# A change to a kernel

A Trainium2 kernel in raw Bass. Each change is traced through the code before it is run; then its result is given, and at the end why.

## The inputs

From the reference program:

~~~python
D_MODEL = 1024
BATCH = 1
SEQ = 256
DEPTH = 2
MEM_LEN = 256
BRANCH_WIDTH = D_MODEL // 2
N_BRANCH = 4
RWKV_HEAD_DIM = 64
RWKV_HEADS = BRANCH_WIDTH // RWKV_HEAD_DIM
RWKV_LORA = 64
RWKV_GN_EPS = 64e-5
MLA_NOPE = 64
MLA_ROPE = 32
MLA_V = 64
MLA_HEADS = BRANCH_WIDTH // MLA_V
MLA_Q_LORA = 3 * D_MODEL // 8
MLA_KV_LORA = D_MODEL // 4
ROPE_THETA = 10000.0
Q_BLOCK = 128
CONV_KERNEL = 31
XATTN_HEADS = 4
XATTN_HEAD_DIM = BRANCH_WIDTH // XATTN_HEADS
DEEPNORM_ALPHA = (2.0 * DEPTH) ** 0.25
DEEPNORM_BETA = (8.0 * DEPTH) ** -0.25
LN_EPS = 1e-5
RMS_EPS = 1e-6
MASK_VALUE = -1e30
RWKV_SHIFT_COLS = 3 * BRANCH_WIDTH + 2 * RWKV_LORA
SPLIT_SIZES = (
    RWKV_SHIFT_COLS, BRANCH_WIDTH,
    MLA_Q_LORA, MLA_KV_LORA, MLA_ROPE, BRANCH_WIDTH,
    2 * BRANCH_WIDTH, BRANCH_WIDTH,
    BRANCH_WIDTH, BRANCH_WIDTH,
    N_BRANCH * D_MODEL,
)
SPLIT_POINTS = tuple(int(s) for s in np.cumsum(SPLIT_SIZES)[:-1])
IN_COLS = int(sum(SPLIT_SIZES))
CTX_LEN = 256
def setup_inputs(seed=0):
    out = dict(first_inputs(seed))
    for name, value in second_inputs(seed + 1).items():
        if name != "x":
            out[name + "_2"] = value
    return out
def setup_inputs(seed=0):
    import zlib
    import numpy as np
    out = dict(_drawn_inputs(seed))
    spreads = {}
    factors = {'mem': 6.805,
     'b_gate': 8.0,
     'rwkv_w2': 8.0,
     'rwkv_a0': 8.0,
     'rwkv_a2': 2.935,
     'rwkv_k_k': 8.0,
     'rwkv_k_a': 8.0,
     'rwkv_lnx_g': 8.0,
     'rwkv_lnx_b': 8.0,
     'mla_q_norm': 8.0,
     'mla_w_uq': 4.362,
     'mla_kv_norm': 8.0,
     'mla_w_ukv': 3.08,
     'conv_b': 8.0,
     'conv_ln_g': 8.0,
     'conv_ln_b': 8.0,
     'xattn_w_mem_kv': 6.552,
     'b_mod_2': 2.957,
     'g_pre_2': 8.0,
     'g_post_2': 8.0,
     'na_rpb_2': 8.0,
     'swa_sink_2': 8.0}
    for name, (base, spread) in spreads.items():
        noise = np.random.default_rng([zlib.crc32(name.encode()), seed]).standard_normal(out[name].shape)
        drawn = base * np.exp(spread * noise) if base else spread * noise
        out[name] = __import__('jax').numpy.asarray(drawn.astype(out[name].dtype))
    for name, factor in factors.items():
        out[name] = (out[name] * factor).astype(out[name].dtype)
    return out
~~~

## The kernel

This version passes the check below. Parts that the changes do not touch are left out, as marked.

~~~python
import math
from contextlib import ExitStack
import numpy as np
import concourse.bass as bass
from concourse import mybir
F32 = mybir.dt.float32
F32R = mybir.dt.float32r
I32 = mybir.dt.int32
ALU = mybir.AluOpType
ACT = mybir.ActivationFunctionType
AX = mybir.AxisListType
P = 128
D = 1024
KD = D // P
T = 256
NT = T // P
DEPTH = 2
W = 512
KW = W // P
# ... lines 20 to 22 left out
PAN = 2048
RING = 4
PANELS1 = 96
MODS = 18
PAIRS = MODS // 2
MERGE_ORDER = (4, 5, 2, 3, 6, 7, 0, 1)
PANEL, USE, TURNS = {}, {}, [0, 0]
# ... lines 30 to 34 left out
        USE[name] = (bank, TURNS[bank])
        TURNS[bank] += 1
def stream_of_a_layer():
    at = [0]
    def one(name):
        turn(at[0], name)
        at[0] = 1 - at[0]
# ... lines 42 to 62 left out
        at[0] = 1 - at[0]
# ... lines 64 to 137 left out
NCON = _at
# ... lines 139 to 176 left out
def first_model(nc, io, x_tok, mod, early, out=None):
    with ExitStack() as ctx:
        def sb(name, shape, dt=F32):
            return ctx.enter_context(nc.sbuf_tensor("m1_" + name, shape, dt))
        con = early["con"]
        ring = sb("ring", [P, RING, PAN])
        hT = sb("hT", [P, N_UNITS, T])
        with ExitStack() as place:
            xF = place.enter_context(nc.sbuf_tensor("m1_xF", [P, KD, T], F32))
        xT = sb("xT", [P, KD, T], F32R)
# ... lines 187 to 193 stand in the diff
        sinb = sb("sinb", [P, T])
# ... lines 195 to 206 stand in the diff
            return wk(at, n).rearrange("p (u t) -> p u t", t=T)
        def c(name, n=P):
            return con[:, CON[name]:CON[name] + n]
        def v(name, i=0, rows=slice(0, P)):
            return vec[rows, VEC1[name] + i:VEC1[name] + i + 1]
# ... lines 212 to 242 left out
        def mats(at, n, step=1):
# ... lines 244 to 261 left out
        slot = [s["slot0"], s["slot1"], s["slot2"], s["slot3"]]
        pow_ps, pow_dve, pow_act = ([s[n + "0"], s[n + "1"]] for n in ("pow_ps", "pow_dve", "pow_act"))
        bank_free = [s["bank_free0"], s["bank_free1"]]
# ... lines 265 to 268 left out
        def _(sp):
# ... lines 270 to 277 left out
            sp.dma_start(ring[:, 2, :], io["panels1"][2, :, :]).then_inc(slot[2], 16)
            sp.dma_start(ring[:, 3, :], io["panels1"][3, :, :]).then_inc(slot[3], 16)
            sp.dma_start(cin[:, :, :].rearrange("p k s -> p (k s)"), io["c"]).then_inc(s["c_in"], 16)
            sp.dma_start(early["vec"][:, :], io["vec2"]).then_inc(early["loaded"], 16)
            def panels(g0, g1):
                with sp.Fori(g0, g1) as g:
                    for p in range(RING):
                        sp.wait_ge(s["panel_used"], (g - 1) * RING + p + 1)
                        sp.dma_start(ring[:, p, :], io["panels1"][bass.ds(g * RING + p, 1), :, :]
                                     .rearrange("o p n -> p (o n)")).then_inc(slot[p], 16)
            panels(1, PANELS1 // RING)
            for n in range(PANELS1, PANELS1 + RING):
                sp.wait_ge(s["panel_used"], n - RING + 1)
                if n == PANELS1:
                    sp.dma_start(ring[:, 0, 0:PAN // 2], io["panels1"][n, :, 0:PAN // 2]).then_inc(s["first_in"], 16)
                    sp.dma_start(ring[:, 0, PAN // 2:], io["panels1"][n, :, PAN // 2:]).then_inc(slot[0], 16)
# ... lines 294 to 300 stand in the diff
                sp.wait_ge(s["out_st"], 16)
        @block.gpsimd
        def _(pool):
# ... lines 304 to 306 left out
            for l in range(DEPTH):
                for c_ in range(SPLITS):
                    pool.wait_ge(s["high_in"], l * SPLITS + c_ + 1)
                    nc.gpsimd.tensor_tensor(ws[:, c_ % 3, 1, :], ring[:, PANEL[("in", c_)] % RING, :],
                                            ws[:, c_ % 3, 0, :].bitcast(F32), ALU.subtract).then_inc(s["split_in"], 1)
                pool.wait_ge(s["panel_used"], l * PANELS1 + PANEL[("in", 23)] + 1)
                nc.gpsimd.tensor_tensor(xF[:, :, :], xT[:, :, :].bitcast(F32), xT_low[:, :, :].bitcast(F32), ALU.add)\
                    .then_inc(s["xF_in"], 1)
                pool.wait_ge(s["o_done"], 4 * l + 4)
                nc.gpsimd.tensor_tensor(idle, idle, idle, ALU.add)
# ... lines 317 to 322 stand in the diff
            def transpose(out, in_):
                return nc.tensor.transpose(out, in_, ident)
            for l in range(DEPTH):
                def panel(name):
                    n = PANEL[name]
                    pe.wait_ge(slot[n % RING], (l * (PANELS1 // RING) + n // RING + 1) * 16)
                    return ring[:, n % RING, :]
                def free(name):
                    b, k = USE[name]
                    pe.wait_ge(bank_free[b], l * TURNS[b] + k + 1)
# ... lines 333 to 397 left out
                out_ = free(("mem", 0))
# ... lines 399 to 586 left out
                for i in range(NT):
# ... lines 588 to 686 left out
                    def inputs(ch):
                        rows = halves[ch]
                        for h in range(HEADS):
                            at = slice(h * 64, (h + 1) * 64)
                            out_ = A(4 + ch)[64 * (h % 2):64 * (h % 2) + 64, (h // 2) * 64:(h // 2 + 1) * 64]
# ... lines 692 to 737 left out
                for n in range(4):
                    pe.wait_ge(s["merged"], 8 * l + (7 if n < 2 else 8))
                    w = panel(("out", n)).rearrange("p (k c) -> p k c", c=D)
                    for i in range(NT):
# ... lines 742 to 744 left out
                                          w[:, k, hf * 512:(hf + 1) * 512],
                                          start=(n == 0 and k == 0), stop=(n == 3 and k == 1))
# ... lines 747 to 752 stand in the diff
            act.sem_inc(bank_free[0], 1)
            act.sem_inc(bank_free[1], 1)
# ... lines 755 to 759 left out
            for l in range(DEPTH):
                def used(name):
                    act.wait_ge(s["panel_used"], l * PANELS1 + PANEL[name] + 1)
                def mod_rows(w):
                    used(("mod", 4 * w + 3))
                    b = USE[("row", w)][0]
                    a_(mrow[:, w % 2, :], bank[:, b, :], ACT.Copy).then_inc(bank_free[b], 1)
                def mod_columns(w):
                    act.wait_ge(s["mcol_ps"], l * PAIRS + w + 1)
                    b = USE[("col", w)][0]
                    a_(mod[:, bass.ds(l * 144 + 16 * w, 16)], bank[:, b, 0:16], ACT.Copy).then_inc(bank_free[b], 1)
                def gate(q, p):
# ... lines 772 to 776 left out
                    for u in range(2):
                        at = q * 4 + p * 2 + u
                        last = a_(sgate(t)[:, 2 * p + u, :], bank[:, b, u * T:(u + 1) * T], ACT.Tanh,
                                  bias=half_b[:, at:at + 1], scale=0.5)
# ... lines 781 to 784 left out
                def high(c_):
                    n = PANEL[("in", c_)]
                    act.wait_ge(slot[n % RING], (l * (PANELS1 // RING) + n // RING + 1) * 16)
                    a_(ws[:, c_ % 3, 0, :], ring[:, n % RING, :], ACT.Copy).then_inc(s["high_in"], 1)
                for n in range(2):
                    used(("mem", n))
                    a_(kmT[:, 2 * n:2 * n + 2, :], bank[:, n, :].rearrange("p (u t) -> p u t", t=T),
                       ACT.Copy).then_inc(bank_free[n], 1)
# ... lines 793 to 795 left out
                act.dma_start(vec[:, :], io["vec1"][bass.ds(l, 1), :, :].rearrange("o p n -> p (o n)")).then_inc(s["vec_in"], 16)
                act.dma_start(lora[:, :], io["lora"][bass.ds(l, 1), :, :].rearrange("o p n -> p (o n)")).then_inc(s["vec_in"], 16)
                for n in range(4):
                    act.wait_ge(s["xT_ps"], 4 * l + n + 1)
                    i, q = n // 2, n % 2
# ... lines 801 to 806 stand in the diff
                for n in range(24):
                    if n + 2 < 24:
                        high(n + 2)
                    used(("in", n))
                    units_in = 1 if n == U_L // 2 else 2
                    a_(hT[:, 2 * n:2 * n + units_in, :], bank[:, n % 2, 0:units_in * T].rearrange("p (u t) -> p u t", t=T),
                       ACT.Copy if n < 16 else ACT.Silu).then_inc(bank_free[n % 2], 1)
# ... lines 814 to 816 left out
                    if n == 6:
                        act.drain()
                        a_(lat_sq, hT[:, U_QL:U_QL + 5, :], ACT.Square).then_inc(s["lat_sq_in"], 1)
# ... lines 820 to 851 left out
                for a in range(4):
# ... lines 853 to 855 left out
                    for h in range(nh):
# ... lines 857 to 862 left out
                        last = a_(prob[:, at], src, ACT.Exp, bias=small[:, h:h + 1], scale=sc,
                                  accum_out=small[:, 8 + h:9 + h])
# ... lines 865 to 912 left out
                for i in range(NT):
# ... lines 914 to 943 left out
                    a_(Y[:, i, :], A(3), ACT.Copy).then_inc(s["y_in"], 1)
# ... lines 945 to 947 left out
                a_(Ysq, Y[:, :, :].rearrange("p i c -> p (i c)"), ACT.Square).then_inc(s["ysq_in"], 1)
                act.wait_ge(s["ystd_req"], 2 * l + 2)
                a_(small[:, 48:64], small[:, 32:48], ACT.Sqrt, bias=eps_gn[:, :], scale=1.0 / 64).then_inc(s["ystd_in"], 1)
# ... lines 951 to 953 left out
                for k in range(KW):
                    last = a_(brT[:, k, :], A(4 + k // 2)[:, (k % 2) * T:(k % 2 + 1) * T], ACT.Identity,
                              bias=v("lnx_b", k), scale=v("lnx_g", k))
                last.then_inc(s["yaff_in"], 1)
                gate(1, 1)
# ... lines 959 to 964 stand in the diff
        def _(dve):
# ... lines 966 to 971 left out
            dve.sem_inc(s["layer_done"], 1)
            dve.wait_ge(s["loaded"], 32)
# ... lines 974 to 992 left out
            dve.sem_inc(s["ang_in"], 1)
            dve.wait_ge(s["trig_in"], 1)
# ... lines 995 to 1000 stand in the diff
                for n in range(4):
# ... lines 1002 to 1004 left out
                    V.tensor_tensor(xT_low[at], A(n).rearrange("p (k t) -> p k t", t=P), xT[at].bitcast(F32),
                                    ALU.subtract).then_inc(s["xT_split"], 1)
# ... lines 1007 to 1269 left out
                V.tensor_tensor(Y3, Y3, small[:, 32:48].unsqueeze(2).broadcast_to([P, 16, 64]), ALU.subtract).then_inc(s["ystd_req"], 1)
# ... lines 1271 to 1276 left out
                V.tensor_tensor(Y3, Y3, small[:, 48:64].unsqueeze(2).broadcast_to([P, 16, 64]), ALU.mult).then_inc(s["yn_in"], 1)
                dve.wait_ge(s["yaff_in"], l + 1)
                V.tensor_tensor(brT[:, 0:4, :], brT[:, 0:4, :], bv, ALU.add)
                dve.drain()
                V.tensor_tensor(brT[:, 0:4, :], brT[:, 0:4, :], hT[:, U_GR:U_GR + 4, :], ALU.mult)
                dve.drain()
# ... lines 1283 to 1288 stand in the diff
                        dve.wait_ge(s["out_ps"], l + 1)
                    else:
                        dve.wait_ge(s["panel_used"], l * PANELS1 + PANELS1)
                    for hf in range(2):
                        V.scalar_tensor_tensor(yln[:, i, hf * 512:(hf + 1) * 512], x_tok[:, i, hf * 512:(hf + 1) * 512],
# ... lines 1294 to 1330 left out
def layout_first(inp):
    panels = np.zeros((DEPTH * PANELS1, P, PAN), np.float32)
    vec = np.zeros((DEPTH, P, NVEC1), np.float32)
    lora = np.zeros((DEPTH, P, W), np.float32)
    rows = np.zeros((DEPTH, 2 * D), np.float32)
    splits = np.cumsum([1664, 512, 384, 256, 32, 512, 1024, 512, 512, 512])
    for l in range(DEPTH):
# ... lines 1338 to 1341 left out
        def place(name, panel):
# ... lines 1343 to 1377 left out
        rows[l] = np.concatenate([inp["ln_g"][l], inp["ln_b"][l]])
# ... lines 1379 to 1381 left out
def first_io(t):
    io = dict(t)
# ... lines 1384 to 1389 left out
T2 = 512
FF = 22
HS = 4
HD = 64
PANELS2 = 80
AT_W1A, AT_W2A, AT_IN, AT_V, AT_OUT, AT_W1B, AT_W2B = 0, 22, 33, 41, 43, 47, 69
F_AQ, F_BQ, F_BQS, F_FU, F_BKS, F_AK, F_BK = 0, 3, 6, 9, 11, 12, 15
# ... lines 1397 to 1400 left out
    CON2[_name] = _at
    _at += _n
# ... lines 1403 to 1408 stand in the diff
        c[:, CON2[name]:CON2[name] + a.shape[1]] = a
    p = np.arange(P)
# ... lines 1411 to 1422 left out
    scale = 1.0 / math.sqrt(T * HD)
# ... lines 1424 to 1428 left out
    col = t % 64
    start = np.clip(col - 8, 0, 48)[:, None]
    put("columns", both(np.where((col[None, :] >= start) & (col[None, :] < start + 16), 0.0, -1e30)))
    return c
def second_model(nc, io, x_tok, mod, early, out):
    with ExitStack() as ctx:
        def sb(name, shape, dt=F32):
# ... lines 1436 to 1459 stand in the diff
        probT = y[:, 0:2, :].rearrange("p b (k q) -> p b k q", q=P)
        ab = y[:, 2:4, :].rearrange("p i (h c) -> p (i h) c", h=2)
        modv = mod[:, :].rearrange("p (l m k s) -> p l m k s", l=DEPTH, m=9, k=KD)
        eps = small[:, 60:61]
        def c(name, n=P, at=0):
            return con[:, CON2[name] + at:CON2[name] + at + n]
        def tok(i):
# ... lines 1467 to 1475 stand in the diff
                for l in range(DEPTH) for sub in range(3)]
        NEW_X = [sum(c[3] for c in SUBS[:e]) for e in range(len(SUBS) + 1)]
# ... lines 1478 to 1483 stand in the diff
        def first_panel(l, sub):
            return l * PANELS2 + (AT_W1A, AT_IN, AT_W1B)[sub]
        @block.sync
        def _(sp):
            def biases(l):
                for i in range(NT):
                    for half in range(2):
                        qr = 2 * i + half
                        for h in range(6):
                            sp.dma_start(bias[64 * half:64 * half + 64, i, h, :].rearrange("p (r c) -> p r c", r=4),
                                         io["rpb"][l, h, 7 - qr:11 - qr, :, :].rearrange("r q c -> q r c"))\
                                .then_inc(s["bias_dma"], 16)
            def panels(g0, g1):
                with sp.Fori(g0, g1) as g:
                    for p in range(2):
# ... lines 1499 to 1506 stand in the diff
                g0, g1 = ((l - 1) * PANELS2) // 2, ((l - 1) * PANELS2 + AT_OUT + 5) // 2
                panels(max(g0, 1), g1)
                sp.wait_ge(s["mx_in"], 24 * l)
                biases(l)
            panels(g1, SHARED // 2 + 1)
            for n in range(SHARED // 2 * 2 + 2, DEPTH * PANELS2):
                sp.wait_ge(s["split_in"], n - 1)
                if n - 1 > SHARED:
                    sp.wait_ge(s["split_dve"], n - 1 - SHARED)
                sp.dma_start(ring[:, n % 2, :], io["panels2"][n, :, :]).then_inc(slot[n % 2], 16)
            for i in range(NT):
                sp.wait_ge(s["x_new"], NEW_X[-1] - NT + i + 1)
                sp.dma_start(out[0, i * P:(i + 1) * P, :], x_tok[:, i, :]).then_inc(s["out_st"], 16)
            sp.wait_ge(s["out_st"], 16 * NT)
        @block.gpsimd
        def _(pool):
# ... lines 1523 to 1525 left out
            def split(p):
                nc.gpsimd.tensor_scalar(ws[:, p, 0, :], ring[:, p, :], 1.0, 0.0, ALU.mult, ALU.add)
# ... lines 1528 to 1536 stand in the diff
                nc.gpsimd.tensor_tensor(gate, gate, gate, ALU.add)
                pool.drain()
            def split_half(p):
                nc.gpsimd.tensor_scalar(ws[:, p, 0, :], ring[:, p, :], 1.0, 0.0, ALU.mult, ALU.add).then_inc(s["high_in"], 1)
                pool.drain()
                nc.gpsimd.tensor_tensor(ws[:, p, 1, 0:PAN // 2], ring[:, p, 0:PAN // 2],
                                        ws[:, p, 0, 0:PAN // 2].bitcast(F32), ALU.subtract).then_inc(s["split_in"], 1)
# ... lines 1544 to 1548 left out
            def normalised(n):
                _, i, g = ITEMS[n]
                pool.wait_ge(s["rec_in"], n + 1)
# ... lines 1552 to 1595 left out
        def _(pe):
            mm = nc.tensor.matmul
            def parts(out, w, w_low, a, a_low, start, stop):
                mm(out, w, a, start=start, stop=False)
                mm(out, w, a_low, start=False, stop=False)
# ... lines 1601 to 1610 stand in the diff
            def gate_rows():
                pe.wait_ge(s["mods_in"], 1)
                pe.wait_ge(s["aT_split"], 2 * KD)
                nc.tensor.transpose(bank[0:DEPTH * 6 * KD, 4, 0:P], gg[:, :, :, :].rearrange("p e s k -> p (e s k)"), ident)\
                    .then_inc(s["gg_ps"], 1)
            def stream_of(e, b, b0, st, units, least):
                w = ws[:, b, :, :].rearrange("p h (u k c) -> p h u k c", u=2, k=KD)
# ... lines 1618 to 1624 stand in the diff
                return last
# ... lines 1626 to 1633 stand in the diff
                if not second:
                    last.then_inc(s["used"], 1)
                split(1)
                stream_of(e, b[1], 2, 0, (0,), KD)
                if two:
                    transposed(e, 1)
                last = stream_of(e, b[1], 2, 0, (1,), KD)
                if not second:
                    last.then_inc(s["used"], 1)
                else:
                    for p in range(2):
                        stream_of(e, b[p], 2 * p, 1, (0, 1), 0).then_inc(s["used"], 1)
# ... lines 1646 to 1732 left out
            for l in range(DEPTH):
# ... lines 1734 to 1766 left out
                def fourier(st):
                    for ch in range(2):
                        out_ = bank[:, 6 + st, ch * T:(ch + 1) * T]
# ... lines 1770 to 1859 left out
        def _(act):
            a_ = nc.scalar.activation
            def square_out(e, i, last_panel):
# ... lines 1863 to 1865 left out
                else:
                    act.wait_ge(s["used"], last_panel + 1)
                a_(y[:, i, :].rearrange("p (h c) -> p h c", h=2), bank[:, 2 * i:2 * i + 2, :], ACT.Square,
                   accum_out=small[:, 8 + i:9 + i])
                act.drain()
                a_(small[:, 12 + i:13 + i], small[:, 8 + i:9 + i], ACT.Sqrt, bias=eps, scale=1.0 / D).then_inc(s["ysd_in"], 1)
            def square_in(e, i):
                if e:
                    act.wait_ge(s["x_new"], NEW_X[e - 1] + i + 1)
                a_(y[:, i, :], tok(i), ACT.Square, accum_out=small[:, i:i + 1])
# ... lines 1876 to 1890 stand in the diff
                    a_(at, at, ACT.Identity, scale=gsc[:, 3 * l + sub, kk, st:st + 1], bias=modv[:, l, 3 * sub, kk, st:st + 1])
                act.drain()
# ... lines 1893 to 1903 stand in the diff
                if ins:
                    square_in(e, 0)
                if outs > NT:
                    square_out(e - 1, 2, last_panel)
                if ins:
# ... lines 1909 to 1966 left out
            for l in range(DEPTH):
# ... lines 1968 to 1971 left out
                for n in range(8):
# ... lines 1973 to 1975 left out
                    for u in range(2):
                        unit = 2 * n + u
                        tokens = T2 if full or unit >= F_AK else T
                        last = a_(fT[:, unit, 0:tokens], bank[:, 2 * (n % 2) + u, 0:tokens], ACT.Copy,
                                  scale=0.125 if unit < F_FU else 1.0)
# ... lines 1981 to 1992 left out
                def exps(n):
# ... lines 1994 to 1999 left out
                    for h in range(2):
                        last = a_(prob[:, n % 3, h * T2:h * T2 + keys], bank[:, 2 * (n % 2) + h, 0:keys], ACT.Exp,
                                  bias=small[:, m + h:m + h + 1], accum_out=small[:, m + 4 + h:m + 5 + h])
# ... lines 2003 to 2038 left out
        def _(dve):
            V = nc.vector
# ... lines 2041 to 2063 stand in the diff
                V.reciprocal(r, r)
                dve.drain()
# ... lines 2066 to 2078 left out
                V.scalar_tensor_tensor(out, out, small[:, 12 + i:13 + i], halves(rows[:, i // 2, :]), ALU.mult, ALU.mult)
            def added(i):
# ... lines 2081 to 2106 stand in the diff
                    added(i)
                for i in range(NT if ins else 0):
# ... lines 2109 to 2111 left out
                if ins:
# ... lines 2113 to 2254 left out
def layout_second(inp):
    panels = np.zeros((DEPTH * PANELS2, P, PAN), np.float32)
    vec = np.zeros((P, NVEC2), np.float32)
    rpb = np.zeros((DEPTH, 6, 15, 64, 64), np.float32)
    for l in range(DEPTH):
# ... lines 2260 to 2279 left out
        vec[:, VEC2["b_mod"] + 72 * l:VEC2["b_mod"] + 72 * (l + 1)] = columns(inp["b_mod_2"][l])
        vec[:, VEC2["sink"] + 6 * l:VEC2["sink"] + 6 * (l + 1)] = inp["swa_sink_2"][l][None, :]
    vec[:, 0:48] = columns(inp["g_pre_2"].reshape(-1))
    vec[:, 48:96] = columns(inp["g_post_2"].reshape(-1))
# ... lines 2284 to 2295 stand in the diff
    import concourse.bacc as bacc
    from concourse.bass_utils import run_bass_kernel_spmd
# ... lines 2298 to 2301 left out
    io = {name: nc.dram_tensor("in_" + name, a.shape, mybir.dt.from_np(a.dtype), kind="ExternalInput").ap()
# ... lines 2303 to 2307 left out
~~~

## The check

Each version is built for the chip and then run in the instruction-level simulator with its race detector on. The run must end, and the outputs must be finite and agree with the reference within bounds. A version can fail by a data race, a semaphore race, a deadlock, NaN or inf, wrong values, a read of memory that it has not written, or a refusal by the build. The simulator fills memory that was never written with NaN and refuses most reads of bytes that still belong to an earlier tile.

## Change 1, to the kernel above

~~~diff
--- before.py
+++ after.py
@@ -187,7 +187,6 @@
         cin = sb("cin", [P, KD, 2])
         cact = sb("cact", [P, KD, 34])
         memT = early["mem"][:, :].rearrange("p (k t) -> p k t", t=T)
-        brT = sb("brT", [P, 4 * KW, T])
         vec = sb("vec", [P, NVEC1])
         lora = sb("lora", [P, W])
         cosb = sb("cosb", [P, T])
@@ -195,12 +194,12 @@
         small = sb("small", [P, 192])
         half_b = sb("half_b", [P, 32])
         ext = sb("ext", [P, 14, T])
-        with ExitStack() as place:
-            work = place.enter_context(nc.sbuf_tensor("m1_work", [P, 73 * T], F32))
-        ws = sb("ws", [P, 3, 2, PAN], F32R)
-        xT_low = sb("xT_low", [P, KD, T], F32R)
-        sb("work_rest", [P, 17 * T])
-        bank = ctx.enter_context(nc.psum_tensor("m1_bank", [P, 8, 512], F32))
+        work, ws, xT_low, brT = (early[n] for n in ("work", "ws1", "xT_low", "brT"))
+        ring2, ws2, aT, aT_low, y_ctx = (early[n] for n in ("ring", "ws", "aT", "aT_low", "rows"))
+        gsc, gg, small2, vec2, s2 = (early[n] for n in ("gsc", "gg", "small", "vec", "s"))
+        ctx_tok = early["mem"][:, :].rearrange("p (i d) -> p i d", d=D)
+        modv = mod[:, :].rearrange("p (l m k s) -> p l m k s", l=DEPTH, m=9, k=KD)
+        bank = early["bank"]
         def wk(at, n):
             return work[:, at * T:(at + n) * T]
         def units(at, n):
@@ -294,7 +293,9 @@
                 else:
                     sp.dma_start(ring[:, n % RING, :], io["panels1"][n, :, :]).then_inc(slot[n % RING], 16)
             panels(PANELS1 // RING + 1, DEPTH * PANELS1 // RING)
-            sp.dma_start(early["mem"][:, :].rearrange("p (i d) -> p i d", d=D), io["ctx"]).then_inc(early["loaded"], 16)
+            sp.wait_ge(s["y_in"], NT * DEPTH)
+            for p in range(2):
+                sp.dma_start(ring2[:, p, :], io["panels2"][p, :, :]).then_inc(s2[f"slot{p}"], 16)
             if out is not None:
                 sp.wait_ge(s["layer_done"], DEPTH + 1)
                 sp.dma_start(out[0, :, :].rearrange("(i p) d -> p i d", p=P), x_tok[:, :, :]).then_inc(s["out_st"], 16)
@@ -317,6 +318,13 @@
                 pool.drain()
                 for rows, n in ((slice(0, 64), 1), (slice(0, 64), 3), (slice(64, 128), 0), (slice(64, 128), 2)):
                     nc.gpsimd.memset(AR[rows, :, :, n, :], 0.0).then_inc(s["zeros_in"], 1)
+            pool.drain()
+            for p in range(2):
+                pool.wait_ge(s2[f"slot{p}"], 16)
+                nc.gpsimd.tensor_scalar(ws2[:, p, 0, :], ring2[:, p, :], 1.0, 0.0, ALU.mult, ALU.add)
+                pool.drain()
+                nc.gpsimd.tensor_tensor(ws2[:, p, 1, :], ring2[:, p, :], ws2[:, p, 0, :].bitcast(F32), ALU.subtract)\
+                    .then_inc(s2["split_in"], 1)
         @block.tensor
         def _(pe):
             mm = nc.tensor.matmul
@@ -747,6 +755,26 @@
                         if n == 3 and i == 0:
                             last.then_inc(s["out_ps"], 1)
                     last.then_inc(s["panel_used"], 1)
+                    if n == 1 and l == DEPTH - 1:
+                        for b in range(2):
+                            pe.wait_ge(bank_free[b], DEPTH * TURNS[b] + 1)
+                        for i in range(NT):
+                            pe.wait_ge(s2["xn_in"], i + 1)
+                            for k in range(KD):
+                                last = transpose(bank[:, k // 2, (k % 2) * T + i * P:(k % 2) * T + (i + 1) * P],
+                                                 y_ctx[:, i, k * P:(k + 1) * P])
+                                if i == NT - 1 and k % 2:
+                                    last.then_inc(s2["xn_ps"], 1)
+            pe.wait_ge(s2["split_in"], 1)
+            w = ws2[:, 0, :, :].rearrange("p h (u k c) -> p h u k c", u=2, k=KD)
+            for k in range(KD):
+                if k % (KD // 2) == 0:
+                    pe.wait_ge(s2["aT_split"], k + KD // 2)
+                for u in range(2):
+                    out_ = bank[:, u, T:2 * T]
+                    mm(out_, w[:, 0, u, k, :], aT[:, k, T:2 * T], start=(k == 0), stop=False)
+                    mm(out_, w[:, 0, u, k, :], aT_low[:, k, T:2 * T], start=False, stop=False)
+                    mm(out_, w[:, 1, u, k, :], aT[:, k, T:2 * T], start=False, stop=(k == KD - 1))
         @block.scalar
         def _(act):
             a_ = nc.scalar.activation
@@ -801,6 +829,8 @@
                     a_(xT[:, 4 * q:4 * q + 4, i * P:(i + 1) * P],
                        A(n).rearrange("p (k t) -> p k t", t=P), ACT.Copy).then_inc(s["xT_sb"], 1)
                 used(("mem", 3))
+                if l == DEPTH - 1:
+                    act.dma_start(ctx_tok, io["ctx"]).then_inc(early["loaded"], 16)
                 for n in range(2):
                     a_(vmem[:, n, :], bank[:, n, :], ACT.Copy).then_inc(bank_free[n], 1)
                 act.wait_ge(s["vec_in"], 32 * (l + 1))
@@ -959,6 +989,31 @@
                 mod_columns(8)
                 act.wait_ge(s["rw_done"], l + 1)
                 act.dma_start(ln_rows, io["ln_rows"][bass.ds(l, 1), :].partition_broadcast(P)).then_inc(s["rows_in"], 16)
+                if l == DEPTH - 1:
+                    act.wait_ge(early["loaded"], 32)
+                    act.wait_ge(s2["eps_in"], 1)
+                    for i in range(NT):
+                        a_(y_ctx[:, i, :], ctx_tok[:, i, :], ACT.Square, accum_out=small2[:, NT + i:NT + i + 1])
+                        act.drain()
+                        a_(small2[:, 4 + NT + i:5 + NT + i], small2[:, NT + i:NT + i + 1], ACT.Sqrt, bias=small2[:, 60:61],
+                           scale=1.0 / D).then_inc(s2["sd_in"], 1)
+                    for i in range(NT):
+                        act.wait_ge(s2["rn_in"], i + 1)
+                        a_(y_ctx[:, i, :], ctx_tok[:, i, :], ACT.Copy, scale=small2[:, 4 + NT + i:5 + NT + i])\
+                            .then_inc(s2["xn_in"], 1)
+                    act.wait_ge(s2["mods_in"], 1)
+                    for j0 in (0, 2):
+                        act.wait_ge(s2["xn_ps"], j0 + 2)
+                        for k in range(2):
+                            at = bank[:, j0 + 1, k * T:(k + 1) * T]
+                            unit = 2 * (j0 + 1) + k
+                            a_(at, at, ACT.Identity, scale=gsc[:, 0, unit, 1:2], bias=modv[:, 0, 0, unit, 1:2])
+                        act.drain()
+                        for j in (j0 + 1, j0):
+                            if j == j0:
+                                act.wait_ge(s2["op_in"], j0 // 2 + 1)
+                            a_(aT[:, 2 * j:2 * j + 2, T:2 * T], bank[:, j, :].rearrange("p (k t) -> p k t", t=T),
+                               ACT.Copy).then_inc(s2["aT_in"], 1)
                 act.wait_ge(s["ln_var"], l + 1)
                 a_(small[:, 70:72], small[:, 68:70], ACT.Sqrt, bias=eps_ln[:, :]).then_inc(s["ln_std"], 1)
         @block.vector
@@ -995,6 +1050,48 @@
             V.tensor_scalar(sinb[64:128, :], sinb[64:128, :], con[64:128, CON["rope_sign"]:CON["rope_sign"] + 1],
                             None, ALU.mult)
             dve.drain()
+            def context_first():
+                V.memset(small2[:, 60:61], 1e-6).then_inc(s2["eps_in"], 1)
+                dve.wait_ge(early["loaded"], 32)
+                b, k = USE[("col", PAIRS - 1)]
+                dve.wait_ge(bank_free[b], (DEPTH - 1) * TURNS[b] + k + 2)
+                m_all = mod[:, :].rearrange("p (n s) -> p n s", s=2)
+                V.tensor_tensor(m_all, m_all, vec2[:, VEC2["b_mod"]:VEC2["b_mod"] + 144].unsqueeze(2).broadcast_to([P, 144, 2]), ALU.add)
+                dve.drain()
+                for l in range(DEPTH):
+                    for sub in range(3):
+                        j = 3 * l + sub
+                        gp = vec2[:, VEC2["g_pre"] + 8 * j:VEC2["g_pre"] + 8 * j + 8].unsqueeze(2).broadcast_to([P, KD, 2])
+                        gq = vec2[:, VEC2["g_post"] + 8 * j:VEC2["g_post"] + 8 * j + 8].unsqueeze(2).broadcast_to([P, KD, 2])
+                        V.scalar_tensor_tensor(gsc[:, j, :, :], modv[:, l, 3 * sub + 1, :, :], 1.0, gp, ALU.add, ALU.mult)
+                        V.scalar_tensor_tensor(gg[:, j, :, :].rearrange("p s k -> p k s"), modv[:, l, 3 * sub + 2, :, :],
+                                               1.0 if sub == 1 else 0.5, gq, ALU.mult, ALU.mult)
+                dve.drain()
+                dve.sem_inc(s2["mods_in"], 1)
+                for i in range(NT):
+                    dve.wait_ge(s2["sd_in"], i + 1)
+                    r, total = small2[:, 4 + NT + i:5 + NT + i], small2[:, NT + i:NT + i + 1]
+                    t, u = small2[:, 48:49], small2[:, 50:51]
+                    V.tensor_scalar(t, total, 1.0 / D, 1e-6, ALU.mult, ALU.add)
+                    V.reciprocal(r, r)
+                    dve.drain()
+                    V.tensor_scalar(u, r, r, t, ALU.mult, ALU.mult)
+                    dve.drain()
+                    V.tensor_scalar(u, u, -0.5, 1.5, ALU.mult, ALU.add)
+                    dve.drain()
+                    V.tensor_scalar(r, r, u, None, ALU.mult)
+                    dve.drain()
+                    dve.sem_inc(s2["rn_in"], 1)
+                for j0 in (0, 2):
+                    dve.wait_ge(s2["xn_ps"], j0 + 1)
+                    for k in (2 * j0, 2 * j0 + 1):
+                        at = bank[:, j0, (k % 2) * T:(k % 2 + 1) * T]
+                        last = V.tensor_scalar(at, at, gsc[:, 0, k, 1:2], modv[:, 0, 0, k, 1:2], ALU.mult, ALU.add)
+                    last.then_inc(s2["op_in"], 1)
+                    for n, j in enumerate((j0 + 1, j0)):
+                        dve.wait_ge(s2["aT_in"], j0 + n + 1)
+                        V.tensor_tensor(aT_low[:, 2 * j:2 * j + 2, T:2 * T], bank[:, j, :].rearrange("p (k t) -> p k t", t=T),
+                                        aT[:, 2 * j:2 * j + 2, T:2 * T].bitcast(F32), ALU.subtract).then_inc(s2["aT_split"], 2)
             def over_heads(x, n):
                 return x.unsqueeze(1).broadcast_to([x.shape[0], n, x.shape[-1]])
             for l in range(DEPTH):
@@ -1283,6 +1380,8 @@
                 dve.sem_inc(s["rw_done"], 1)
                 for q in (0, 1):
                     merge(q)
+                if l == DEPTH - 1:
+                    context_first()
                 stats = small[:, 112:136].rearrange("p (i k) -> p i k", i=2)
                 for i in range(NT):
                     if i == 0:
@@ -1403,6 +1502,7 @@
 NCON2 = _at
 VEC2 = {"g_pre": 0, "g_post": 48, "b_mod": 96, "sink": 240}
 NVEC2 = 252
+EARLY = "slot0 slot1 split_in eps_in mods_in sd_in xn_in xn_ps aT_in aT_split op_in rn_in".split()
 def constants_second():
     c = np.zeros((P, NCON2), np.float32)
     def put(name, a):
@@ -1436,24 +1536,18 @@
             return ctx.enter_context(nc.sbuf_tensor("m2_" + name, shape, dt))
         con = sb("con", [P, NCON2])
         vec, ctx_tok = early["vec"], early["mem"][:, :].rearrange("p (i d) -> p i d", d=D)
-        ring = sb("ring", [P, 2, PAN])
-        ws = sb("ws", [P, 2, 2, PAN], F32R)
+        ring, ws, aT, aT_low, rows, gsc, gg, small = (early[n] for n in (
+            "ring", "ws", "aT", "aT_low", "rows", "gsc", "gg", "small"))
         y = sb("y", [P, 4, D])
-        aT = sb("aT", [P, KD, T2], F32R)
         hidT = sb("hidT", [P, FF, T2])
         sg = sb("sg", [P, 2, T2])
-        rows = sb("rows", [P, 2, D])
         bias = sb("bias", [P, NT, 6, T])
-        aT_low = sb("aT_low", [P, KD, T2], F32R)
         with ExitStack() as attention:
             prob = attention.enter_context(nc.sbuf_tensor("m2_prob", [P, 3, 2 * T2], F32))
         hs = sb("hs", [P, HS, 2, T2], F32R)
-        gsc = sb("gsc", [P, DEPTH * 3, KD, 2])
-        gg = sb("gg", [P, DEPTH * 3, 2, KD])
         gg_rows = sb("gg_rows", [DEPTH * 6 * KD, P])
         gg_dram = nc.dram_tensor("m2_gg_dram", (DEPTH * 3, 2 * D), F32).ap()
-        small = sb("small", [P, 104 + 6 * DEPTH])
-        bank = ctx.enter_context(nc.psum_tensor("m2_bank", [P, 8, 512], F32))
+        bank = early["bank"]
         hid = hidT[:, :, :].rearrange("p u t -> p (u t)")
         fT = hidT[:, 0:16, :]
         v_tok = hid[:, 16 * T2:20 * T2].rearrange("p (i c) -> p i c", c=512)
@@ -1467,9 +1561,9 @@
             return x_tok[:, i, :] if i < NT else ctx_tok[:, i - NT, :]
         ident = early["con"][:, CON["ident"]:CON["ident"] + P]
         s = {n: ctx.enter_context(nc.semaphore("m2_" + n)) for n in (
-            "slot0 slot1 high_in split_in split_dve tables bias_dma used eps_in mods_in sd_in xn_in xn_ps aT_in aT_split op_in rn_in gg_ps gg_st "
+            "high_in split_dve tables bias_dma used gg_ps gg_st "
             "rows_in h_free sg_in hs_free hs_in hs_split acc_in ysd_in x_new f_free roped v_in "
-            "sc_ps mx_in exp_in pt_ps pt_sb rec_in norm_in o_ps o_high o_split v_ps ab_ps ab_in f_ps f_in f_split out_st").split()}
+            "sc_ps mx_in exp_in pt_ps pt_sb rec_in norm_in o_ps o_high o_split v_ps ab_ps ab_in f_ps f_in f_split out_st").split()} | early["s"]
         slot = [s["slot0"], s["slot1"]]
         block = ctx.enter_context(nc.Block())
         SUBS = [(l, sub, 2 if (l == DEPTH - 1 and sub == 2) else 4, 2 if (l == DEPTH - 1 and sub > 0) else 4)
@@ -1478,6 +1572,12 @@
         ACC = [sum(c[3] - 1 for c in SUBS[:e]) for e in range(len(SUBS) + 1)]
         IN_TILES = [sum(c[2] for c in SUBS[:e]) for e in range(len(SUBS) + 1)]
         IN_STREAMS = [n // NT for n in IN_TILES]
+        def tile_at(e, i):
+            return IN_TILES[e] + (i + NT * (e == 0)) % (2 * NT)
+        def stream_at(e, st):
+            return IN_STREAMS[e] + (st + (e == 0)) % 2
+        def banks_at(e, st):
+            return 4 * (st + (e == 0))
         IN_F = [0, 2]
         ITEMS = [(l, i, g) for l in range(DEPTH) for i in range(4 if l < DEPTH - 1 else 2) for g in range(6)]
         SHARED = (DEPTH - 1) * PANELS2 + AT_W1B + 2
@@ -1499,8 +1599,6 @@
                         sp.wait_ge(s["split_in"], (g - 1) * 2 + p + 1)
                         sp.dma_start(ring[:, p, :], io["panels2"][bass.ds(g * 2 + p, 1), :, :]
                                      .rearrange("o p n -> p (o n)")).then_inc(slot[p], 16)
-            for p in range(2):
-                sp.dma_start(ring[:, p, :], io["panels2"][p, :, :]).then_inc(slot[p], 16)
             sp.dma_start(con[:, :], io["con2"]).then_inc(s["tables"], 16)
             biases(0)
             for l in range(1, DEPTH):
@@ -1528,9 +1626,6 @@
                 pool.drain()
                 nc.gpsimd.tensor_tensor(ws[:, p, 1, :], ring[:, p, :], ws[:, p, 0, :].bitcast(F32), ALU.subtract)\
                     .then_inc(s["split_in"], 1)
-            for p in range(2):
-                pool.wait_ge(slot[p], 16)
-                split(p)
             def come(p, loads, used):
                 pool.wait_ge(slot[p], loads * 16)
                 pool.wait_ge(s["used"], used)
@@ -1601,10 +1696,10 @@
                 return mm(out, w_low, a, start=False, stop=stop)
             def transposed(e, st):
                 for i in range(NT):
-                    pe.wait_ge(s["xn_in"], IN_TILES[e] + NT * st + i + 1)
+                    pe.wait_ge(s["xn_in"], tile_at(e, NT * st + i) + 1)
                     for j in range(KD // 2):
                         for k in (2 * j, 2 * j + 1):
-                            last = nc.tensor.transpose(bank[:, 4 * st + j, (k % 2) * T + i * P:(k % 2) * T + (i + 1) * P],
+                            last = nc.tensor.transpose(bank[:, banks_at(e, st) + j, (k % 2) * T + i * P:(k % 2) * T + (i + 1) * P],
                                                        y[:, NT * st + i, k * P:(k + 1) * P], ident)
                         if i == NT - 1:
                             last.then_inc(s["xn_ps"], 1)
@@ -1618,7 +1713,7 @@
                 at = slice(st * T, (st + 1) * T)
                 for k in range(KD):
                     if k % (KD // 2) == 0:
-                        pe.wait_ge(s["aT_split"], KD * (IN_STREAMS[e] + st) + max(k + KD // 2, least))
+                        pe.wait_ge(s["aT_split"], KD * stream_at(e, st) + max(k + KD // 2, least))
                     for u in units:
                         last = parts(bank[:, b0 + u, at], w[:, 0, u, k, :], w[:, 1, u, k, :],
                                      aT[:, k, at], aT_low[:, k, at], k == 0, k == KD - 1)
@@ -1626,8 +1721,12 @@
             def lead(e, n0, second):
                 def split(p):
                     pe.wait_ge(s["split_in"], n0 + p + 1)
-                two = SUBS[e][2] > NT
+                two = SUBS[e][2] > NT and e > 0
                 b = [n0 % 2, (n0 + 1) % 2]
+                if e == 0:
+                    split(1)
+                    stream_of(e, b[1], 2, 1, (0, 1), KD)
+                    second = False
                 transposed(e, 0)
                 split(0)
                 last = stream_of(e, b[0], 0, 0, (0, 1), KD // 2)
@@ -1876,15 +1975,15 @@
                 act.drain()
                 a_(small[:, 4 + i:5 + i], small[:, i:i + 1], ACT.Sqrt, bias=eps, scale=1.0 / D).then_inc(s["sd_in"], 1)
             def scaled(e, i):
-                act.wait_ge(s["rn_in"], IN_TILES[e] + i + 1)
+                act.wait_ge(s["rn_in"], tile_at(e, i) + 1)
                 a_(y[:, i, :], tok(i), ACT.Copy, scale=small[:, 4 + i:5 + i]).then_inc(s["xn_in"], 1)
             def high(e, st, j0):
                 l, sub = SUBS[e][0:2]
-                base = IN_STREAMS[e] + st
+                base = stream_at(e, st)
                 if e == 0:
                     act.wait_ge(s["mods_in"], 1)
                 act.wait_ge(s["xn_ps"], 4 * base + j0 + 2)
-                b = 4 * st + j0 + 1
+                b = banks_at(e, st) + j0 + 1
                 for k in range(2):
                     at = bank[:, b, k * T:(k + 1) * T]
                     kk = 2 * (j0 + 1) + k
@@ -1893,11 +1992,11 @@
                 for j in (j0 + 1, j0):
                     if j == j0:
                         act.wait_ge(s["op_in"], 2 * base + j0 // 2 + 1)
-                    a_(aT[:, 2 * j:2 * j + 2, st * T:(st + 1) * T], bank[:, 4 * st + j, :].rearrange("p (k t) -> p k t", t=T),
+                    a_(aT[:, 2 * j:2 * j + 2, st * T:(st + 1) * T], bank[:, banks_at(e, st) + j, :].rearrange("p (k t) -> p k t", t=T),
                        ACT.Copy).then_inc(s["aT_in"], 1)
             def transition(e, last_panel=None):
                 outs = SUBS[e - 1][3] if e else 0
-                ins = SUBS[e][2] if e < len(SUBS) else 0
+                ins = (SUBS[e][2] if e else NT) if e < len(SUBS) else 0
                 a_(small[:, 62:63], eps, ACT.Sqrt)
                 for i in range(min(outs, NT)):
                     square_out(e - 1, i, last_panel)
@@ -2041,23 +2140,9 @@
             def bc(x, n):
                 return x.unsqueeze(1).broadcast_to([x.shape[0], n, x.shape[-1]])
             dve.sem_inc(s["h_free"], 2)
-            V.memset(eps, 1e-6).then_inc(s["eps_in"], 1)
             nsink = small[:, 104:104 + 6 * DEPTH]
-            dve.wait_ge(early["loaded"], 32)
-            m_all = mod[:, :].rearrange("p (n s) -> p n s", s=2)
-            V.tensor_tensor(m_all, m_all, vec[:, VEC2["b_mod"]:VEC2["b_mod"] + 144].unsqueeze(2).broadcast_to([P, 144, 2]), ALU.add)
-            dve.drain()
-            for l in range(DEPTH):
-                for sub in range(3):
-                    j = 3 * l + sub
-                    gp = vec[:, VEC2["g_pre"] + 8 * j:VEC2["g_pre"] + 8 * j + 8].unsqueeze(2).broadcast_to([P, KD, 2])
-                    gq = vec[:, VEC2["g_post"] + 8 * j:VEC2["g_post"] + 8 * j + 8].unsqueeze(2).broadcast_to([P, KD, 2])
-                    V.scalar_tensor_tensor(gsc[:, j, :, :], modv[:, l, 3 * sub + 1, :, :], 1.0, gp, ALU.add, ALU.mult)
-                    V.scalar_tensor_tensor(gg[:, j, :, :].rearrange("p s k -> p k s"), modv[:, l, 3 * sub + 2, :, :], 1.0 if sub == 1 else 0.5, gq,
-                                           ALU.mult, ALU.mult)
             V.tensor_scalar(nsink, vec[:, VEC2["sink"]:VEC2["sink"] + 6 * DEPTH], -1.0, None, ALU.mult)
             dve.drain()
-            dve.sem_inc(s["mods_in"], 1)
             def inverse(r, total):
                 t, u = small[:, 48:49], small[:, 50:51]
                 V.tensor_scalar(t, total, 1.0 / D, 1e-6, ALU.mult, ALU.add)
@@ -2081,26 +2166,26 @@
                 out = bank[:, 2 * i:2 * i + 2, :]
                 V.tensor_tensor(halves(tok(i)), halves(tok(i)), out, ALU.add).then_inc(s["x_new"], 1)
             def normed(e, i):
-                dve.wait_ge(s["sd_in"], IN_TILES[e] + i + 1)
+                dve.wait_ge(s["sd_in"], tile_at(e, i) + 1)
                 inverse(small[:, 4 + i:5 + i], small[:, i:i + 1])
                 dve.sem_inc(s["rn_in"], 1)
             def low(e, st, j0):
                 l, sub = SUBS[e][0:2]
                 at = slice(st * T, (st + 1) * T)
-                base = IN_STREAMS[e] + st
+                base = stream_at(e, st)
                 dve.wait_ge(s["xn_ps"], 4 * base + j0 + 1)
                 for k in (2 * j0, 2 * j0 + 1):
-                    out = bank[:, 4 * st + j0, (k % 2) * T:(k % 2 + 1) * T]
+                    out = bank[:, banks_at(e, st) + j0, (k % 2) * T:(k % 2 + 1) * T]
                     last = V.tensor_scalar(out, out, gsc[:, 3 * l + sub, k, st:st + 1], modv[:, l, 3 * sub, k, st:st + 1],
                                            ALU.mult, ALU.add)
                 last.then_inc(s["op_in"], 1)
                 for n, j in enumerate((j0 + 1, j0)):
                     dve.wait_ge(s["aT_in"], 4 * base + j0 + n + 1)
-                    V.tensor_tensor(aT_low[:, 2 * j:2 * j + 2, at], bank[:, 4 * st + j, :].rearrange("p (k t) -> p k t", t=T),
+                    V.tensor_tensor(aT_low[:, 2 * j:2 * j + 2, at], bank[:, banks_at(e, st) + j, :].rearrange("p (k t) -> p k t", t=T),
                                     aT[:, 2 * j:2 * j + 2, at].bitcast(F32), ALU.subtract).then_inc(s["aT_split"], 2)
             def transition(e):
                 outs = SUBS[e - 1][3] if e else 0
-                ins = SUBS[e][2] if e < len(SUBS) else 0
+                ins = (SUBS[e][2] if e else NT) if e < len(SUBS) else 0
                 for i in range(min(outs, NT)):
                     branch(e - 1, i)
                     dve.drain()
@@ -2284,12 +2369,29 @@
     return {"panels2": panels, "vec2": vec, "rpb": rpb, "con2": constants_second(), "ctx": inp["ctx_2"][0]}
 def program(nc, io, out):
     with ExitStack() as ctx:
-        x_tok = ctx.enter_context(nc.sbuf_tensor("x_tok", [P, NT, D], F32))
-        mod = ctx.enter_context(nc.sbuf_tensor("mod", [P, DEPTH * 9 * KD * 2], F32))
-        early = {"vec": ctx.enter_context(nc.sbuf_tensor("m2_vec", [P, NVEC2], F32)),
-                 "con": ctx.enter_context(nc.sbuf_tensor("m1_con", [P, NCON], F32)),
-                 "mem": ctx.enter_context(nc.sbuf_tensor("memT_ctx", [P, NT * D], F32)),
-                 "loaded": ctx.enter_context(nc.semaphore("m2_loaded"))}
+        def sb(name, shape, dt=F32):
+            return ctx.enter_context(nc.sbuf_tensor(name, shape, dt))
+        x_tok = sb("x_tok", [P, NT, D])
+        mod = sb("mod", [P, DEPTH * 9 * KD * 2])
+        early = {"vec": sb("m2_vec", [P, NVEC2]), "con": sb("m1_con", [P, NCON]), "mem": sb("memT_ctx", [P, NT * D]),
+                 "bank": ctx.enter_context(nc.psum_tensor("bank", [P, 8, 512], F32)),
+                  "loaded": ctx.enter_context(nc.semaphore("m2_loaded")),
+                 "gsc": sb("m2_gsc", [P, DEPTH * 3, KD, 2]), "gg": sb("m2_gg", [P, DEPTH * 3, 2, KD]),
+                 "small": sb("m2_small", [P, 104 + 6 * DEPTH]),
+                 "s": {n: ctx.enter_context(nc.semaphore("m2_" + n)) for n in EARLY}}
+        with ExitStack() as place:
+            early["work"] = place.enter_context(nc.sbuf_tensor("m1_work", [P, 73 * T], F32))
+        with ExitStack() as place:
+            early["ws1"] = place.enter_context(nc.sbuf_tensor("m1_ws", [P, 3, 2, PAN], F32R))
+            early["xT_low"] = place.enter_context(nc.sbuf_tensor("m1_xT_low", [P, KD, T], F32R))
+        early["ring"] = sb("m2_ring", [P, 2, PAN])
+        early["ws"] = sb("m2_ws", [P, 2, 2, PAN], F32R)
+        early["aT_low"] = sb("m2_aT_low", [P, KD, T2], F32R)
+        early["rows"] = sb("m2_rows", [P, 2, D])
+        sb("work_rest", [P, T])
+        with ExitStack() as place:
+            early["brT"] = place.enter_context(nc.sbuf_tensor("m1_brT", [P, 4 * KW, T], F32))
+        early["aT"] = sb("m2_aT", [P, KD, T2], F32R)
         first_model(nc, io, x_tok, mod, early)
         second_model(nc, io, x_tok, mod, early, out)
 def kernel(**inputs):
~~~

### Trace

1. The diff in order.
 - first_model drops its own `brT`, `work`, `ws`, `xT_low` and `bank`; it takes them, and `ring2`, `ws2`, `aT`, `aT_low`, `y_ctx`, `gsc`, `gg`, `small2`, `vec2`, `s2`, from `early`.
 - SP: the `ctx` load is removed; panels 0 and 1 of `panels2` load after `y_in`.
 - Pool: splits both panels into `ws2` and raises `split_in`.
 - PE: context transposes into banks 0-3 after out panel 1; a closing matmul group in banks 0 and 1, columns T:2T.
 - ACT: `ctx` DMA; norm, scale and the high half of `aT`. DVE: `context_first`.
 - second_model: shared buffers and semaphores, `tile_at`, `stream_at`, `banks_at`; first loads, splits and setup removed; `lead` changed.
 - `program`: new allocation order.

2. Layout, bytes from base B where the first placement starts. `work` takes 73*1024 = 74752 and is released. `ws1` takes 49152 and `xT_low` 8192, ending at 57344, and are released. The lasting tensors then fill 0-16384 (`ring`), to 49152 (`ws`), to 65536 (`aT_low`), to 73728 (`rows`), and to 74752 (`work_rest`). `brT` is 74752-91136, and `aT` lands on exactly those bytes. No later tensor intrudes on `work`: 16384+32768+16384+8192+1024 equals 74752. In T-units of `work`, `ring2` is 0-15, `ws2` 16-47, `aT_low` 48-63, `y_ctx` 64-71.

3. Does space grow too far? First model: `gsc`, `gg` and `small` add 384+384+464 = 1232 bytes, and the rest is moved. Second model: the same tensors as before, plus `work_rest`, 1024 bytes. `NCON` and `NCON2` are left out, so the total cannot be formed; growth is about 1 KiB. PSUM has one tensor of 8 banks, allocated once.

4. Is `memT` overwritten while read? The DMA follows `used(("mem", 3))` in the last layer on ACT, so PE has completed every mem panel. `loaded` gets 16 from `vec2` and 16 from `ctx`; ACT and DVE both wait for 32, the full sum, so neither can pass on a partial count.

5. `brT` against `aT`. ACT writes `aT` after `xn_ps` >= 2. PE raises that after out panel 1, behind all its merge matmuls; the Trainium skill's TensorE page states that matmuls start and complete in program order. DVE has run both merges before `eps_in`, which ACT awaited. The printed readers of `brT` are finished.

6. `ring2` and `ws2` overwrite units 0-47 once `y_in` reaches 4. `y_in` rises once per i per layer, so 2*2 = 4 is the final Y copy of layer 1. Which later values (`Ysq`, `bv`, gates, merged, `yln`) sit in units 0-47 is decided in lines 195-261, mostly left out. The same holds for `aT_low` and `y_ctx`, written after the merges while out panels 2 and 3 run. The printed lines show no collision.

7. Modulation. `mod_columns(8)` frees its bank after k earlier turns; with the opening increment the count is (DEPTH-1)*TURNS+k+2, exactly what DVE awaits. Then `m_all` is added, drained, `gsc` and `gg` written, drained, `mods_in` raised. ACT awaits `mods_in` before using bias and scale.

8. Norm. `eps_in` follows the memset of column 60. ACT squares tile i into column 2+i, drains, and writes the root to 6+i with `sd_in`. DVE refines it with a drain between dependent steps and increments `rn_in`. ACT scales and raises `xn_in` to 1 and 2; PE waits 1 and 2. Those waits cannot cycle: ACT waits for DVE's merges, and DVE's merges need nothing that ACT issues after this block on the printed lines.

9. Banks for the transposes. Banks 0 and 1: `DEPTH*TURNS[b]+1` is every turn freed plus the opening increment. Banks 2 and 3: could out sums live there? Lines 742-744 and `A` are left out, so this stays unresolved. `xn_ps` rises once per bank, 1 to 4. For j0=0 DVE takes bank 0 at 1 and ACT bank 1 at 2. ACT drains, copies bank 1, `aT_in`=1, then DVE reads bank 1; ACT awaits `op_in`=1 before bank 0, `aT_in`=2, then DVE reads bank 0. For j0=2 the values are 3, 4 and `op_in`=2. The engines never share a bank here.

10. The closing matmuls write banks 0 and 1. At k=0 the wait is `aT_split` >= 4, after DVE has read both banks (two increments of 2); at k=4 it is 8. Writing over transposed data is therefore ordered. `ws2[:, 0]` is covered by `split_in` >= 1. Each bank has one open group, so its start flag destroys nothing live.

11. Continuation in `lead(0)`. `split(1)` waits `split_in` >= 2. `stream_of(e, b[1], 2, 1, (0, 1), KD)`: `stream_at(0,1)` = 0+2%2 = 0, so it waits for 8, already there; it fills banks 2 and 3 at T:2T. `transposed(0, 0)`: `tile_at` gives 2 and 3, so `xn_in` >= 3 and 4, and `banks_at(0,0)` = 4, banks 4-7. Then `stream_at(0,0)` = 1, waits 12 and 16, and banks 0 and 1 columns 0:T are filled. Does that start flag hurt T:2T? It clears bits, not data, as the skill's PSUM page states, and that group is complete.

12. `used` for e=0: `second = False` gives one increment after panel 0's last stream and one after panel 1's: two, as before. Panel 0's context half precedes on the same queue. For e=1, `IN_TILES[1]` = 4 and `IN_STREAMS[1]` = 2, matching 2+2 tiles and 1+1 streams.

13. Removed blocks. Slots are at 16 and `split_in` at 2 when second_model starts, which the refill waits `(g - 1) * 2 + p + 1` and later splits expect. `eps`, `mods_in`, `gsc`, `gg` exist from the first model. `gate_rows` awaits `aT_split` 16 = 8 context + 8 main. `nsink` remains, with its drain. `s` keeps all names through `| early["s"]`.

14. Operand legality: Pool touches SBUF only; transposes are F32 with an F32 identity; matmuls take F32R operands; DVE's PSUM forms have one PSUM tensor input. Names inside `context_first` are bound.

15. The counts all agree, and no printed line fails. The riskiest access is the panel load into former `work` bytes, ordered by `sp.wait_ge(s["y_in"], NT * DEPTH)`; next come banks 2 and 3 under the context transposes, whose other user is unprinted. The forecast is a pass, with the unseen work map as the remaining doubt.

Verdict before the run: it passes the check (chance of passing: 66 in 100).

### Result

The version passed the check.

## Why change 1 passed

A near version read memory that it had not written, or went out of bounds:

~~~text
RuntimeError: Attempt to read data for psum tensor m2_bank (id: 2) accessed memory that's potentially conflicting with
  - m1_bank (line 202, 
~~~

From that version to this one:

~~~diff
--- before.py
+++ after.py
@@ -200,5 +200,5 @@
         ctx_tok = early["mem"][:, :].rearrange("p (i d) -> p i d", d=D)
         modv = mod[:, :].rearrange("p (l m k s) -> p l m k s", l=DEPTH, m=9, k=KD)
-        bank = ctx.enter_context(nc.psum_tensor("m1_bank", [P, 8, 512], F32))
+        bank = early["bank"]
         def wk(at, n):
             return work[:, at * T:(at + n) * T]
@@ -1548,5 +1548,5 @@
         gg_rows = sb("gg_rows", [DEPTH * 6 * KD, P])
         gg_dram = nc.dram_tensor("m2_gg_dram", (DEPTH * 3, 2 * D), F32).ap()
-        bank = ctx.enter_context(nc.psum_tensor("m2_bank", [P, 8, 512], F32))
+        bank = early["bank"]
         hid = hidT[:, :, :].rearrange("p u t -> p (u t)")
         fT = hidT[:, 0:16, :]
@@ -2375,5 +2375,6 @@
         mod = sb("mod", [P, DEPTH * 9 * KD * 2])
         early = {"vec": sb("m2_vec", [P, NVEC2]), "con": sb("m1_con", [P, NCON]), "mem": sb("memT_ctx", [P, NT * D]),
-                 "loaded": ctx.enter_context(nc.semaphore("m2_loaded")),
+                 "bank": ctx.enter_context(nc.psum_tensor("bank", [P, 8, 512], F32)),
+                  "loaded": ctx.enter_context(nc.semaphore("m2_loaded")),
                  "gsc": sb("m2_gsc", [P, DEPTH * 3, KD, 2]), "gg": sb("m2_gg", [P, DEPTH * 3, 2, KD]),
                  "small": sb("m2_small", [P, 104 + 6 * DEPTH]),
~~~

The change carries a result across the two models in PSUM. In `first_model`, PE ends with matmuls into `out_ = bank[:, u, T:2 * T]`, banks 0 and 1. `second_model` does not recompute them: `lead` for `e == 0` computes the context half of the second panel only, in banks 2 and 3. The later readers, in left-out lines, therefore need values written in the first model.

What keeps this right is `nc.psum_tensor("bank", [P, 8, 512], F32)` in `program`, taken in both models by `bank = early["bank"]`. One allocation outlives both scopes, so writer and reader use one tensor.

The near version gave each model its own `m1_bank` and `m2_bank`. The simulator refused a read of `m2_bank` as "potentially conflicting with" `m1_bank`; the read is likely one of those carried columns, since the message names no instruction. The rule, from the check and the message, is that the simulator refuses most reads, under another name, of bytes last written under an earlier tensor.

The shared semaphores carry their counts across the handover. The closing group waits `aT_split` 4 and 8, after DVE has read the transposes there. The later start flag in columns 0:T clears written bits, not data, by the PSUM page of the Trainium skill, and the carried group is already complete. Behaviour on a chip: not run.

The trace in hindsight. Steps 10 to 12 recount the waits of the context and main streams (4 and 8, then 8, then 12 and 16), and these agree with the code. One detail is false: step 6 says that `y_ctx` is written while out panels 2 and 3 run, but PE waits for `xn_in` 1 and 2 between out panels 1 and 2, so both tiles of `y_ctx` are written before panel 2 starts; only `aT_low` is written beside panels 2 and 3. The trace states the protecting fact in step 3, "PSUM has one tensor of 8 banks, allocated once", but only as a space remark; it never ties it to the columns written in one model and read in the other. Step 15 ranks the panel load as riskiest instead, so the near version's fault was not tested. Steps 5, 6 and 9 rested on left-out lines: other users of `brT`, the work map and the user of banks 2 and 3. The pass shows that the check found no conflict in them; it settles nothing about the chip.

To carry over. When a change leaves a matmul result in PSUM for a later scope to read, check that both scopes use one tensor allocated outside them, as well as checking banks, columns and semaphore counts.
